# A change to a kernel

A Trainium2 kernel in raw Bass. Each change is traced through the code before it is run; then its result is given, and at the end why.

## The inputs

From the reference program:

~~~python
D_MODEL = 2048
BATCH = 1
SEQ = 256
DEPTH = 2
HEAD_DIM = 128
GRID_W = 64
BLOCK = 128
EPS = 1e-6
A_HEADS = 8
NA_ROWS = 8
NA_COLS = 16
B_Q_HEADS = 8
B_KV_HEADS = 2
AXIAL_THETA = 10000.0
C_Q_HEADS = 12
C_KV_HEADS = 4
C_WINDOW = 128
C_SIDE_BLOCKS = -(-C_WINDOW // BLOCK)
D_DILATIONS = ((128, 1), (512, 4), (2048, 16))
D_GROUPS = len(D_DILATIONS)
D_SLOTS = 4
D_Q_HEADS = D_GROUPS * D_SLOTS
ROPE_THETA = 500000.0
ROPE_DIMS = HEAD_DIM // 4
FFN_HIDDEN = ((-(-8 * D_MODEL // 3)) + 255) // 256 * 256
N_EVEN = (DEPTH + 1) // 2
N_ODD = DEPTH // 2
AB_IN = (3 * A_HEADS + B_Q_HEADS + 2 * B_KV_HEADS) * HEAD_DIM
AB_OUT = (A_HEADS + B_Q_HEADS) * HEAD_DIM
CD_IN = (C_Q_HEADS + 2 * C_KV_HEADS + D_Q_HEADS + 2 * D_SLOTS) * HEAD_DIM
CD_OUT = (C_Q_HEADS + D_SLOTS) * HEAD_DIM
kernel_name = "hybrid_natten_axial_window_dilated_encoder"
_drawn_inputs = setup_inputs
def setup_inputs(seed: int = 0) -> dict:
    key = jax.random.key(seed)
    ks = jax.random.split(key, 20)
    nrm = lambda k, shape, sc: jax.random.normal(k, shape, jnp.float32) * sc
    gain = lambda k, shape: 1.0 + 0.05 * jax.random.normal(k, shape, jnp.float32)
    return {
        "x": nrm(ks[0], (BATCH, SEQ, D_MODEL), 1.0),
        "attn_norm": gain(ks[1], (DEPTH, D_MODEL)),
        "ffn_norm": gain(ks[2], (DEPTH, D_MODEL)),
        "ab_w_in": nrm(ks[3], (N_EVEN, D_MODEL, AB_IN), D_MODEL ** -0.5),
        "ab_w_out": nrm(ks[4], (N_EVEN, AB_OUT, D_MODEL), AB_OUT ** -0.5),
        "a_q_norm": gain(ks[5], (N_EVEN, HEAD_DIM)),
        "a_k_norm": gain(ks[6], (N_EVEN, HEAD_DIM)),
        "a_rpb": nrm(ks[7], (N_EVEN, A_HEADS, 2 * NA_ROWS - 1, 2 * NA_COLS - 1), 0.5),
        "b_q_norm": gain(ks[8], (N_EVEN, HEAD_DIM)),
        "b_k_norm": gain(ks[9], (N_EVEN, HEAD_DIM)),
        "cd_w_in": nrm(ks[10], (N_ODD, D_MODEL, CD_IN), D_MODEL ** -0.5),
        "cd_w_out": nrm(ks[11], (N_ODD, CD_OUT, D_MODEL), CD_OUT ** -0.5),
        "c_q_norm": gain(ks[12], (N_ODD, HEAD_DIM)),
        "c_k_norm": gain(ks[13], (N_ODD, HEAD_DIM)),
        "c_sink": nrm(ks[14], (N_ODD, C_Q_HEADS), 0.5),
        "d_q_norm": gain(ks[15], (N_ODD, HEAD_DIM)),
        "d_k_norm": gain(ks[16], (N_ODD, HEAD_DIM)),
        "w_gate": nrm(ks[17], (DEPTH, D_MODEL, FFN_HIDDEN), D_MODEL ** -0.5),
        "w_up": nrm(ks[18], (DEPTH, D_MODEL, FFN_HIDDEN), D_MODEL ** -0.5),
        "w_down": nrm(ks[19], (DEPTH, FFN_HIDDEN, D_MODEL), FFN_HIDDEN ** -0.5),
    }
def setup_inputs(seed=0):
    import zlib
    import numpy as np
    out = dict(_drawn_inputs(seed))
    spreads = {}
    factors = {'attn_norm': 2.739,
     'a_q_norm': 5.45,
     'a_k_norm': 6.192,
     'b_q_norm': 8.0,
     'b_k_norm': 8.0,
     'c_q_norm': 8.0,
     'c_k_norm': 8.0,
     'c_sink': 8.0,
     'd_q_norm': 8.0,
     'd_k_norm': 8.0}
    for name, (base, spread) in spreads.items():
        noise = np.random.default_rng([zlib.crc32(name.encode()), seed]).standard_normal(out[name].shape)
        drawn = base * np.exp(spread * noise) if base else spread * noise
        out[name] = __import__('jax').numpy.asarray(drawn.astype(out[name].dtype))
    for name, factor in factors.items():
        out[name] = (out[name] * factor).astype(out[name].dtype)
    return out
~~~

## The kernel

This version passes the check below. Parts that the changes do not touch are left out, as marked.

~~~python
from contextlib import ExitStack
import concourse.bass as bass
from concourse import mybir
F32 = mybir.dt.float32
F32R = mybir.dt.float32r
BF16 = mybir.dt.bfloat16
ALU = mybir.AluOpType
ACT = mybir.ActivationFunctionType
AX = mybir.AxisListType
P = 128
SEQ = 256
TOK = SEQ // P
D_MODEL = 2048
FFN = 5632
DH = 128
N = 512
KC = D_MODEL // P
HC = FFN // P
XT = D_MODEL // N
HT = FFN // N
# ... lines 21 to 23 left out
RING = 4
LEAD = RING - 1
UC = 2
KU = KC // UC
assert KU % RING == 0
PAIRS = HC // 2
SEVEN = (((6, 9, 12, 15), (6, 9, 12, 15)), ((6, 9, 12, 15, 18), (3, 6, 9, 12, 15, 18)))
SEVENS = [[(d, p) for d in range(2) for p in of_layer[d]] for of_layer in SEVEN]
LOW_QUADS = len(SEVENS[0])
PLAIN_END = (16, 19)
TWIN_UNITS = [[(j, p) for p in range(end) for j in range(2)] + [(j, p) for j in range(2) for p in range(end, PAIRS)]
              for end in PLAIN_END]
# ... lines 36 to 41 stand in the diff
UP_PAIRS = KU
UP_PLAIN_END = 6
UP_UNITS = [(j, p) for p in range(UP_PLAIN_END) for j in range(2)]
UP_UNITS += [(j, p) for j in range(2) for p in range(UP_PLAIN_END, UP_PAIRS)]
UPU = len(UP_UNITS)
UP_END = [max(i for i, (tile, _) in enumerate(UP_UNITS) if tile == j) for j in range(2)]
UP_SEVEN = (2, 5)
UP_QUADS = len(UP_SEVEN)
UP_FIRST, UP_LAST = 1, HT - 1
UP_TILES = UP_LAST - UP_FIRST + 1
# ... lines 52 to 136 left out
def plan():
    ph, u, a, b, f, th = {}, 0, 0, 0, 0, 2 * XT
# ... lines 139 to 141 left out
    for layer, (tiles, items, chunks) in enumerate(((AB_TILES, AB_ITEMS, AB_CHUNKS), (CD_TILES, CD_ITEMS, CD_CHUNKS))):
# ... lines 143 to 157 left out
class Steps:
    def __init__(self, eng, sem):
        self.eng, self.sem, self.n = eng, sem, 0
    def then(self, ins):
        self.n += 1
        ins.then_inc(self.sem, 1)
        self.eng.wait_ge(self.sem, self.n)
def encoder(nc, x, attn_gain, ffn_gain, ab_w_in, ab_w_out, a_gain, a_bias, b_gain, cd_w_in, cd_w_out,
            cd_gain, cd_gain_rot, sink, w_gate, w_up, w_down, ident, ident16, masks, axial, partial, out):
    ph, mixers, n_units = plan()
    with ExitStack() as ctx:
# ... lines 169 to 199 left out
        x_res = sb("x_res", [P, TOK, D_MODEL])
        with ExitStack() as norm:
            xt_hi = sb("xt_hi", [P, KC, SEQ], F32R, c=norm)
            xt_lo = sb("xt_lo", [P, KC, SEQ], F32R, c=norm)
# ... lines 204 to 210 left out
        w_raw = sb("w_raw", [P, RING, UC, N])
# ... lines 212 to 219 left out
        stage = [stages[:, k] for k in range(4)]
# ... lines 221 to 260 left out
        ht_hi = sb("ht_hi", [P, HC, SEQ], F32R)
        ht_lo = sb("ht_lo", [P, HC, SEQ], F32R)
        cd_rot_sb = sb("cd_rot_sb", [P, 4, 2, 32])
        x_loaded = [sem(f"x_loaded{h}") for h in range(KU)]
# ... lines 265 to 278 left out
        lo_ready = sem("lo_ready")
        unit_used = sem("unit_used")
# ... lines 281 to 286 left out
        tile_split = sem("tile_split")
        x_stored = sem("x_stored")
# ... lines 289 to 317 left out
        s_summed = sem("s_summed")
        s_hi_ready = sem("s_hi_ready")
        s_ready = sem("s_ready")
        t13_summed = sem("t13_summed")
        t24_summed = sem("t24_summed")
        th_ready = sem("th_ready")
        tl_ready = sem("tl_ready")
        seven_used = sem("seven_used")
        p1_copied = sem("p1_copied")
        combined = sem("combined")
# ... lines 328 to 343 left out
        DOWN_T = ((low_t_raw[:], low_t_hi, low_t_lo), (t_raw[:], t_hi_sb[:], t_lo_sb[:]))
        DOWN_S = ((up_a_raw, up_s_raw, low_s_hi[:], low_s_lo[:]), (a_raw[:], s_raw[:], s_hi[:], s_lo[:]))
# ... lines 346 to 353 left out
        def down_sum(layer, d, p):
            return (layer + 1) * UP_SUMS + layer * LOW_QUADS + SEVENS[layer].index((d, p))
        def down_rows(layer, d, p):
            return (layer + 1) * UP_QUADS + layer * LOW_QUADS + SEVENS[layer].index((d, p))
        def down_combination(layer, d):
            return (layer + 1) * UP_TILES + layer * 2 + d
# ... lines 360 to 363 left out
        def up_combination(layer, i):
            return i + (layer * (UP_TILES + 2) - UP_FIRST)
# ... lines 366 to 427 left out
        def wait_residual(eng, layer, name, n):
            pair, use = residual_use(layer, name, n)
            eng.wait_ge(acc_free[pair], use * 2 + 2)
# ... lines 431 to 434 left out
        def split_count(layer, name, half):
            return ph[name, layer]["th"] - 2 * XT + half + 1
# ... lines 437 to 446 left out
        def _(sp):
            def load(u, slot, src, c0, n, cols, first=False):
                if not first:
                    sp.wait_ge(lo_ready, u - RING + 1)
                rows = src[c0 * P:(c0 + n) * P, cols].rearrange("(c p) n -> p c n", p=P)
                sp.dma_start(w_raw[:, slot, 0:n, :], rows).then_inc(w_loaded[slot], 16)
            def load_first(cols):
                for c, loaded in enumerate((half_loaded, w_loaded[0])):
                    sp.dma_start(w_raw[:, 0, c, :], ab_w_in[c * P:c * P + P, cols]).then_inc(loaded, 16)
                    if c == 0:
                        load_input(1)
            def load_input(h):
                cols = slice(h * UC * P, (h + 1) * UC * P)
                xv = x.rearrange("(t p) n -> p t n", p=P)
                sp.dma_start(x_res[:, :, cols], xv[:, :, cols]).then_inc(x_loaded[h], 16)
            def move_blocks(layer, v):
# ... lines 463 to 465 left out
                for i, (at, p) in enumerate(moves):
# ... lines 467 to 469 left out
                    if v == at:
                        sp.wait_ge(blocks_ready, move + 1)
                        if move:
                            sp.wait_ge(landed, 64 * move)
                        sp.dma_start(block_dram[:, :, 0:run], turn_sb[:, :, 0:run]
                                     ).then_inc(blocks_out, 16)
                    if v == at + 1:
                        sp.wait_ge(blocks_out, 16 * (move + 1))
                        if kind[0] == "k":
                            dst = keys_tensor(kind)[:, m.tiles[p][2] // 4]
                        else:
                            dst = land_sb[:]
                            done = m.finish_rank[p] if p is not None else m.finished + len(m.finish_rank)
                            if done:
                                sp.wait_ge(qk_ready, done)
                            if i == len(moves) - 1:
                                sp.wait_ge(tile_split, split_count(layer, "out", 1))
                        dst = dst.rearrange("p a t c i -> p a (t c i)")
                        for b in range(4):
                            src = block_dram[:, b, 0:run].rearrange("(a j) x -> j a x", a=4)
                            sp.dma_start(dst[32 * b:32 * b + 32], src).then_inc(landed, 64 // 4)
            def move_hidden(layer, i, v, kind):
                if v == kind[1]:
                    sp.wait_ge(blocks_ready, up_move(layer, i) + 1)
                    sp.wait_ge(landed, up_move(layer, i) * 64)
                    sp.dma_start(block_dram[:], turn_sb[:]).then_inc(blocks_out, 16)
                if v == kind[2]:
                    sp.wait_ge(blocks_out, up_move(layer, i) * 16 + 16)
                    for b in range(4):
                        rows = block_dram[:, b].rearrange("(a j) x -> j a x", a=4)
                        sp.dma_start(turn_sb[32 * b:32 * b + 32], rows).then_inc(landed, 16)
            def move_probs(v):
                m = mixers[0]
                for n in range(AB_MOVED):
                    slot, use = n % 2, n // 2
                    if v == m.write_tick(n):
                        sp.wait_ge(probs_turned, n + 1)
                        if use:
                            sp.wait_ge(probs_landed[slot], 64 * use)
                        sp.dma_start(probs_dram[slot].rearrange("p b x -> p (b x)"),
                                     turned_probs(slot)).then_inc(probs_out[slot], 16)
                    if v == m.write_tick(n) + 2:
                        sp.wait_ge(probs_out[slot], 16 * (use + 1))
                        if use:
                            sp.wait_ge(o_full, m.pv_rank[n - 2] + 1)
                        dst = ab_pt[:, slot].rearrange("p t k -> p (t k)").rearrange("p (a x) -> p a x", a=4)
                        for b in range(4):
                            rows = probs_dram[slot, :, b].rearrange("(a j) x -> j a x", a=4)
                            sp.dma_start(dst[32 * b:32 * b + 32], rows).then_inc(probs_landed[slot], 16)
            def move_d_probs(v):
                m = mixers[1]
                for n in range(4):
                    flat = d_pt[:, n].rearrange("p t k -> p (t k)")
                    if v == m.write_tick(n):
                        sp.wait_ge(d_turned, n + 1)
                        sp.dma_start(probs_dram[n % 2].rearrange("p b x -> p (b x)"), flat).then_inc(d_out, 16)
                    if v == m.write_tick(n) + 2:
                        sp.wait_ge(d_out, 16 * (n + 1))
                        if n:
                            sp.wait_ge(d_landed, 64 * n)
                        dst = flat.rearrange("p (a x) -> p a x", a=4)
                        for b in range(4):
                            rows = probs_dram[n % 2, :, b].rearrange("(a j) x -> j a x", a=4)
                            sp.dma_start(dst[32 * b:32 * b + 32], rows).then_inc(d_landed, 16)
# ... lines 534 to 543 left out
            sp.dma_start(ident_sb[:], ident).then_inc(ident_loaded, 16)
            load_input(0)
            for layer in range(2):
                m = mixers[layer]
                for p, (col, _, _) in enumerate(m.tiles):
                    for k in range(KU):
# ... lines 550 to 560 left out
                        if layer == 1 and KU <= KU * p + k < KU + len(all_masks):
                            if k == 0:
                                sp.wait_ge(ot_ready, len(mixers[0].items))
                            dst, rows = all_masks[KU * p + k - KU]
                            sp.dma_start(dst, rows).then_inc(masks_loaded, 16)
                        load(u, k % RING, w_in[layer], UC * k, UC, slice(col * N, col * N + N), first=u < RING)
                        if RING <= u < RING + len(constants) // 2:
                            for dst, src, loaded in constants[2 * (u - RING):2 * (u - RING) + 2]:
                                sp.dma_start(dst, src).then_inc(loaded, 16)
                for i, (n, k) in enumerate(OUT_UNITS):
                    move_blocks(layer, KU * len(m.tiles) + i)
                    if layer == 0:
                        move_probs(KU * len(m.tiles) + i)
                    load(ph["out", layer]["u"] + i, i % RING, w_out[layer], m.chunks[UC * k], UC,
                         slice(n * N, n * N + N))
                def up_tile(i, before, earlier):
                    for idx, (j, p) in enumerate(UP_UNITS):
# ... lines 578 to 581 left out
                        load(up_unit(layer, i, idx), idx % RING, (w_gate, w_up)[j][layer], UC * p, UC, bass.ds(i * N, N))
                for i in range(UP_FIRST + 2):
                    up_tile(i, UP_KINDS[i - 1] if i else None, UP_KINDS[i - 2] if i > 1 else None)
                with sp.Fori(0, UP_TILES - 4) as j:
                    up_tile(j + (UP_FIRST + 2), TWIN, TWIN)
                for i in range(UP_LAST - 1, HT):
                    up_tile(i, UP_KINDS[i - 1], UP_KINDS[i - 2])
                for d in range(XT // 2):
                    for i, (j, p) in enumerate(TWIN_UNITS[layer]):
                        n = 2 * d + j
# ... lines 592 to 597 stand in the diff
            def unit(u, slot, hi, lo, chunks, pair, use, first, last):
                if isinstance(u, int) and u == 0:
                    for c, chunk in enumerate(chunks):
                        pe.wait_ge(*((half_lo, 1) if c == 0 else (lo_ready, 1)))
                        for tok in range(TOK):
                            ts = slice(tok * P, tok * P + P)
                            acc = ACC[pair][:, tok, :]
                            nc.tensor.matmul(acc, hi[:, chunk, ts], w_hi[:, slot, c, :], start=c == 0, stop=False)
                            nc.tensor.matmul(acc, hi[:, chunk, ts], w_lo[:, slot, c, :], start=False, stop=False)
                            mm = nc.tensor.matmul(acc, lo[:, chunk, ts], w_hi[:, slot, c, :], start=False, stop=False)
                    mm.then_inc(unit_used, 1)
                    return
                pe.wait_ge(lo_ready, u + 1)
                for tok in range(TOK):
                    if first:
                        pe.wait_ge(acc_free[pair], use * TOK + (tok + 1 - TOK)) if use_positive(use, tok) else None
                    ts = slice(tok * P, tok * P + P)
                    for c, chunk in enumerate(chunks):
                        acc = ACC[pair][:, tok, :]
                        nc.tensor.matmul(acc, hi[:, chunk, ts], w_hi[:, slot, c, :], start=first and c == 0, stop=False)
                        nc.tensor.matmul(acc, hi[:, chunk, ts], w_lo[:, slot, c, :], start=False, stop=False)
                        end = last and c == len(chunks) - 1
                        mm = nc.tensor.matmul(acc, lo[:, chunk, ts], w_hi[:, slot, c, :], start=False, stop=end)
                    if last and tok == 0:
                        mm.then_inc(acc_done[pair], 1)
                mm.then_inc(unit_used, 1)
# ... lines 624 to 633 left out
            def attention(layer, t):
                m = mixers[layer]
                for n, (kind, h, _, at, _) in enumerate(m.items):
                    if t == at:
                        f = m.fill["p", n]
                        pe.wait_ge(probs_ready, m.head0 + n + 1)
                        pe.wait_ge(t_read[0], XT + f)
                        slot = 0 if kind == "d" else n % 3
                        transposes(lambda kt, qt: probs[:, slot, qt, kt * P:kt * P + P], 0)
                for n in m.pv:
                    kind, h, _, _, at = m.items[n]
                    if t == at:
# ... lines 646 to 650 left out
                        else:
                            pe.wait_ge(t_read[0], XT + m.fill["p", n] + 1)
# ... lines 653 to 656 left out
                        pe.wait_ge(acc_free[0], TOK * (ph["in", layer]["a"] + vp + 1))
# ... lines 658 to 685 left out
            def input_transposes(h):
                pe.wait_ge(x_loaded[h], 16)
                wait_t_free(h)
                transposes(lambda c, tok: x_res[:, tok, (2 * h + c) * P:(2 * h + c + 1) * P], h % 2)
            pe.wait_ge(warm_ready, 1)
            blank = stage[3][:, 0, :].bitcast(BF16)
            def blanks(n):
                for _ in range(n):
                    nc.tensor.matmul(psum[:, OBANK, :], blank[:, 0:P], blank[:, 0:N], start=True, stop=True)
# ... lines 695 to 697 left out
            blanks(3)
            input_transposes(1)
            for layer in range(2):
                m, pi, po, pu, pd = mixers[layer], *(ph[s, layer] for s in ("in", "out", "up", "down"))
                for p in range(len(m.tiles)):
                    for k in range(KU):
                        t = KU * p + k
                        if p == 0:
# ... lines 706 to 713 stand in the diff
                for i, (n, k) in enumerate(OUT_UNITS):
                    chunks = m.chunks[2 * k:2 * k + 2]
                    if n == 0:
                        ready = max(m.pv_rank[j] for j, (kind, h, *_) in enumerate(m.items) if CHUNK_OF[kind] + h in chunks)
                        pe.wait_ge(ot_ready, m.head0 + ready + 1)
                    pair, use = residual_use(layer, "out", n)
                    unit(po["u"] + i, i % RING, ht_hi, ht_lo, chunks, pair, use, k == 0, k == KU - 1)
                    if i < PAIR_UNITS:
                        attention(layer, KU * len(m.tiles) + i)
# ... lines 723 to 726 left out
                def own(acc, rows, p, c, tok, b_hi, b_lo, start, stop=False):
                    ts = slice(tok * P, tok * P + P)
                    return three(acc, rows[0][:, UC * p + c, ts], rows[1][:, UC * p + c, ts], b_hi, b_lo, start, stop)
                def seven_products(odd, u, slot, rows, p, sums, lows, s, rows_done, first, last):
# ... lines 731 to 736 left out
                    mm.then_inc(unit_used, 1)
                    pe.wait_ge(lo_ready, u + 2)
                    pe.wait_ge(s_ready, rows_done)
                    mm = three(bank_of(odd, 1, 0), s_hi_of[:, 3, :], s_lo_of[:, 3, :], w_hi[:, b, 1, :], w_lo[:, b, 1, :],
                               False)
                    mm.then_inc(unit_used, 1)
# ... lines 743 to 748 left out
                def up_tile(i, odd, twin, first=False):
                    for idx, (j, p) in enumerate(UP_UNITS):
                        u = up_unit(layer, i, idx)
                        if first:
                            pe.wait_ge(tile_split, split_count(layer, "out", p))
                        elif idx == 0:
                            pe.wait_ge(acc_free[0], i * TOK + TOK * (pu["a"] - 1))
                            pe.wait_ge(acc_free[1], i * TOK + TOK * (pu["b"] - 1))
                            if twin or isinstance(i, int):
                                done = up_combination(layer, i) if twin else up_combination(layer, UP_LAST + 1)
                                pe.wait_ge(combined, done + 1)
# ... lines 760 to 775 left out
                        mm.then_inc(unit_used, 1)
# ... lines 777 to 782 left out
                pe.wait_ge(combined, up_combination(layer, UP_LAST) + 2)
                def plain_unit(d, i, j, p):
                    if p == 0 and j == 0 and d:
                        pe.wait_ge(combined, down_combination(layer, d) + 1)
# ... lines 787 to 794 left out
                    mm.then_inc(unit_used, 1)
                for d in range(XT // 2):
                    for i, (j, p) in enumerate(TWIN_UNITS[layer]):
                        if d == 0:
                            pe.wait_ge(tile_split, split_count(layer, "up", p))
# ... lines 800 to 814 left out
        def _(act):
            def split(u, slot, n=UC, ring_full=True):
                act.wait_ge(w_loaded[slot], loads(u, slot))
                if ring_full:
                    act.wait_ge(unit_used, u - RING + 1)
# ... lines 820 to 824 left out
            def tok_done(pair, tok, uses, units):
                if tok == 0:
                    act.wait_ge(acc_done[pair], uses)
                else:
                    act.wait_ge(unit_used, units)
# ... lines 830 to 839 left out
            def residual_ssq(layer, name, n):
                wait_residual(act, layer, name, n)
                act.wait_ge(ssq_done, n + XT * LN_OF[name, layer])
# ... lines 843 to 861 left out
            def store(n):
                dst = out.rearrange("(t p) n -> p t n", p=P)
                for tok in range(TOK):
                    act.wait_ge(added, TOK * n + tok + 1)
                    act.dma_start(dst[:, tok, n * N:n * N + N], stage[n % 2][:, tok, :]).then_inc(stored, 16)
            def split_lower(u, slot):
                act.wait_ge(w_loaded[slot], loads(u, slot))
                act.wait_ge(unit_used, u - RING + 1)
                nc.scalar.activation(w_hi[:, slot, 1, :], w_raw[:, slot, 1, :], ACT.Copy).then_inc(hi_ready, 1)
            def sums_hi(s, half, sums):
                raw, high, _ = sums
                act.wait_ge(seven_used, s + 1)
                act.wait_ge(t13_summed if half == 0 else t24_summed, s + 1)
                two = slice(2 * half, 2 * half + 2)
                nc.scalar.activation(high[:, two, :], raw[:, two, :], ACT.Copy).then_inc(th_ready, 1)
            def rows_hi(r, high, raw, s):
                if s is not None:
                    act.wait_ge(seven_used, s + 1)
                act.wait_ge(s_summed, r + 1)
                nc.scalar.activation(high, raw, ACT.Copy).then_inc(s_hi_ready, 1)
            def twin_tiles(layer):
                _, raw, high, _ = DOWN_S[layer]
                for d in range(XT // 2):
                    for i, (j, p) in enumerate(TWIN_UNITS[layer]):
                        u = twin_unit(layer, d, i)
                        seven = p in SEVEN[layer][d]
                        if seven and j == 1:
# ... lines 889 to 893 left out
                        if seven and j == 0:
                            rows_hi(down_rows(layer, d, p), high, raw, down_sum(layer, d, p))
                            for half in range(2):
                                sums_hi(down_sum(layer, d, p), half, DOWN_T[layer])
                        if i == SEVEN_END[layer] + LEAD:
                            act.wait_ge(seven_used, down_sum(layer, d, SEVEN[layer][d][-1]) + 2)
                            if d:
                                act.wait_ge(x_combined, 2 * layer + d)
                            if d and layer == 0:
                                act.wait_ge(ssq_done, 2 + XT * LN_OF["down", 0])
                            nc.scalar.activation(stage[2][:, 0, :], seven_bank(d, 0), ACT.Copy).then_inc(p1_copied, 1)
                        if layer == 1 and d == 1 and i in (1, LEAD + 2):
                            store(0 if i == 1 else 1)
                        if layer == 0 and i == TWIN_END[0][0] + LEAD + 3:
                            residual_ssq(0, "down", 2 * d)
                        if layer == 0 and d == 1 and i == 0:
# ... lines 910 to 916 stand in the diff
                    store(3)
            def silu(layer, i, odd, twin):
                pu = ph["up", layer]
                if twin:
                    act.wait_ge(acc_free[0], i * 2 + (2 * pu["a"] + 2))
                elif i:
                    act.wait_ge(blocks_ready, up_move(layer, i - 1) + 1)
                for tok in range(TOK):
# ... lines 925 to 932 left out
            def hidden_hi(layer, i):
                act.wait_ge(landed, up_move(layer, i) * 64 + 64)
                for c in range(4):
                    dst = ht_hi[:, bass.ds(i * 4 + c, 1), :].rearrange("p c t -> p (c t)")
# ... lines 937 to 939 left out
            def finish_up(layer, i, odd, twin, idx, kind):
                if idx == (SILU_AT if twin else 1):
                    if isinstance(i, int) and i == 0:
                        act.wait_ge(rstd_ready, 2 * layer + 2)
                        act.wait_ge(x_stored, RES["down", layer] + 1)
# ... lines 945 to 976 left out
            def evacuate(layer, p):
                m, pi = mixers[layer], ph["in", layer]
                _, kind, h0 = m.tiles[p]
                if p == 0 and layer:
                    act.wait_ge(rstd_ready, 2 * layer + 1)
                    act.wait_ge(x_stored, RES["out", layer] + 1)
# ... lines 983 to 997 left out
            def scale_first():
                act.wait_ge(rstd_ready, 1)
                act.wait_ge(acc_free[0], TOK)
                act.wait_ge(x_stored, RES["out", 0] + 1)
# ... lines 1002 to 1007 left out
            def attention(layer, t):
# ... lines 1009 to 1016 left out
                for q, p in enumerate(m.qk_tiles):
                    _, kind, h0 = m.tiles[p]
                    cols = 2 * DH if kind == "kv_b" else N
                    if t == m.qk_tick(p, 0):
                        act.wait_ge(acc_free[0], 2 * (ph["in", layer]["a"] + p + 1))
# ... lines 1022 to 1050 left out
                for n, (kind, h, _, at, _) in enumerate(m.items):
                    if at is not None and t == at + 1:
                        f = m.fill["p", n]
                        act.wait_ge(t_full, 2 * XT + f + 1)
# ... lines 1055 to 1098 left out
            for layer in range(2):
                m, pi, po, pu, pd = mixers[layer], *(ph[s, layer] for s in ("in", "out", "up", "down"))
                for p in range(len(m.tiles)):
                    for k in range(KU):
# ... lines 1103 to 1127 left out
                        if layer == 1 and p == 0 and k == LEAD + 2:
                            residual_ssq(0, "down", XT - 1)
                            act.wait_ge(unit_used, pi["u"])
# ... lines 1131 to 1159 left out
            act.wait_ge(stored, 16 * TOK * (XT + 1))
        @block.vector
        def _(dve):
            step = Steps(dve, dve_step)
            nc.vector.memset(stage[3][:, 0, :], 0.0).then_inc(warm_ready, 1)
            def split(u, slot, n=UC):
                dve.wait_ge(hi_ready, u + 1)
                nc.vector.tensor_tensor(w_lo[:, slot, 0:n, :], w_raw[:, slot, 0:n, :],
                                        w_hi[:, slot, 0:n, :].bitcast(F32), ALU.subtract).then_inc(lo_ready, 1)
            def tok_done(pair, tok, uses, units):
                if tok == 0:
                    dve.wait_ge(acc_done[pair], uses)
                else:
                    dve.wait_ge(unit_used, units)
            def fill_to_xt(hi_count, bank, chunk, gain, gain_col):
                dve.wait_ge(t_hi, hi_count)
                for c in range(2):
                    hi = xt_hi[:, bass.ds(chunk + c, 1), :].rearrange("p c t -> p (c t)")
                    lo = xt_lo[:, bass.ds(chunk + c, 1), :].rearrange("p c t -> p (c t)")
                    ins = nc.vector.scalar_tensor_tensor(out=lo, in0=t_bank(bank)[:, c, :],
# ... lines 1180 to 1182 left out
            def residual_add(layer, name, n):
# ... lines 1184 to 1189 left out
                pair, use = residual_use(layer, name, n)
                for tok in range(TOK):
                    tok_done(pair, tok, use + 1, residual_units(layer, name, n))
                    acc = plain_bank(n // 2, n % 2, tok) if name == "down" else ACC[pair][:, tok, :]
                    ins = nc.vector.tensor_tensor(stage[0][:, tok, :], acc,
                                                  x_res[:, tok, bass.ds(n * N, N)], ALU.add)
                    ins.then_inc(acc_free[pair], 1)
            def turn(layer, name, n, q):
                if q == 0:
                    dve.wait_ge(t_hi, n * 2 + ph[name, layer]["th"])
                    wait_residual(dve, layer, name, n)
                    if name == "out":
                        dve.wait_ge(blocks_out, 16 * (mixers[layer].move0 + len(mixers[layer].qk_tiles) + 2))
                src = stage[0].rearrange("p t (c r j) -> p r c t j", c=4, r=4)
                dst = turn_sb[:].rearrange("p c (t q i) -> p q c t i", t=TOK, q=4)
                for r in range(4):
                    ins = nc.vector.transpose(dst[32 * r:32 * r + 32, q], src[32 * q:32 * q + 32, r])
                if q == 3:
                    ins.then_inc(turned, 1)
# ... lines 1209 to 1212 left out
            def residual_lo(layer, name, n):
# ... lines 1214 to 1218 left out
                for half in range(2):
                    dve.wait_ge(t_hi, n * 2 + (ph[name, layer]["th"] + half + 1))
                    for c in range(2 * half, 2 * half + 2):
# ... lines 1222 to 1227 left out
                        for part, src, high in parts:
                            ins = nc.vector.scalar_tensor_tensor(out=part, in0=src,
# ... lines 1230 to 1248 left out
            def hidden(layer, i, odd, twin):
# ... lines 1250 to 1255 left out
                for tok in range(TOK):
                    if not twin:
                        tok_done(1, tok, i + (pu["b"] + 1), up_unit(layer, i, UP_END[1] + 1))
                    ins = nc.vector.scalar_tensor_tensor(out=stage[2][:, tok, :],
# ... lines 1260 to 1270 left out
                    dve.wait_ge(tile_split, i * 2 + (split_count(layer, "up", 0) - 1))
                blocks(up_move(layer, i), stage[2], 4)
            def hidden_lo(layer, i):
                dve.wait_ge(landed, up_move(layer, i) * 64 + 64)
                for c in range(4):
# ... lines 1276 to 1279 left out
                    ins = nc.vector.tensor_tensor(lo, turned_chunk(c), hi.bitcast(F32), ALU.subtract)
# ... lines 1281 to 1307 left out
            def rotate_axial(which, n0, n1, n2):
# ... lines 1309 to 1311 left out
                for tok in range(TOK):
                    for s in range(2):
                        pair = "p h (a s j) -> p h a s j"
# ... lines 1315 to 1317 left out
                        ins = nc.vector.tensor_tensor(dst, src, sin.unsqueeze(1).broadcast_to([P, nh, 2, DH // 4]),
# ... lines 1319 to 1321 left out
            def rotate_partial(which, dst, n1, n0, n2):
                cos = partial_sb[:, which, 0].unsqueeze(2).broadcast_to([P, TOK, 4, 32])
                nc.vector.tensor_tensor(n1, n2, cos, ALU.mult)
                for s in range(2):
                    sin = partial_sb[:, which, 1, :, 16 * s:16 * s + 16].unsqueeze(2).broadcast_to([P, TOK, 4, 16])
                    ins = nc.vector.tensor_tensor(n0[:, :, :, 16 * s:16 * s + 16], n2[:, :, :, 16 - 16 * s:32 - 16 * s],
# ... lines 1328 to 1352 left out
            def scale_heads(layer, q, dst, src):
                nh = dst.shape[2]
                for tok in range(TOK):
                    dve.wait_ge(hrstd_ready, TOK * (mixers[layer].qk0 + q) + tok + 1)
                    r = head_rstd[:, tok, 0:nh].unsqueeze(2).broadcast_to([P, nh, DH])
                    ins = nc.vector.tensor_tensor(dst[:, tok], src[:, tok], r, ALU.mult)
                step.then(ins)
            def query_tile_work(layer, q, p, after):
# ... lines 1361 to 1364 left out
                if after == 1:
                    dve.wait_ge(acc_free[0], 2 * (ph["in", layer]["a"] + p + 1))
# ... lines 1367 to 1411 left out
            def attention(layer, t):
                m = mixers[layer]
                for n in m.pv:
                    kind, h, _, _, at = m.items[n]
                    if t == at + 1:
# ... lines 1417 to 1419 left out
                        nc.vector.tensor_tensor(by_parity(ht_lo[:, c, :], kind), o_view(kind),
                                                by_parity(ht_hi[:, c, :].bitcast(F32), kind),
                                                ALU.subtract).then_inc(ot_ready, 1)
# ... lines 1423 to 1427 left out
                for n, (kind, h, at, *_) in enumerate(m.items):
                    s = n % 4
                    if t == at + 1:
# ... lines 1431 to 1434 left out
                        if kind == "a":
                            dve.wait_ge(bias_loaded[h % 2], 16 * (h // 2 + 1))
                            b = m.banks[n][0]
                            for tok in range(TOK):
                                src = psum[:, SCORES + b, tok * SEQ:tok * SEQ + SEQ]
                                ins = nc.vector.scalar_tensor_tensor(out=logit_sb[:, n % 2, tok], in0=src,
# ... lines 1441 to 1448 left out
                        if kind in "cd":
# ... lines 1450 to 1452 left out
                            if n >= 7:
                                dve.wait_ge(t_full, 2 * XT + m.fill["p", n - 3] + 1)
# ... lines 1455 to 1472 left out
                        else:
                            ins = nc.vector.scalar_tensor_tensor(out=negmax[:, s], in0=rowmax[:, s], scalar=-1.0, in1=sr,
# ... lines 1475 to 1479 left out
                    if t == m.exp_tick(n) + 1:
# ... lines 1481 to 1483 left out
                        if kind == "d":
                            step.then(nc.vector.tensor_tensor(probs[:, 1, :, 0:P], probs[:, 1, :, 0:P],
                                                              probs[:, 1, :, P:SEQ], ALU.add))
                            for par in range(2):
                                ins = nc.vector.tensor_tensor(probs[:, 0, par, par::2], probs[:, 0, par, par::2],
# ... lines 1489 to 1510 left out
            def row_sums(r, p, rows, a_of, s_of):
                pair = slice(UC * p, UC * p + UC)
                if r:
                    dve.wait_ge(s_ready, r)
                step.then(nc.vector.tensor_tensor(a_of, rows[0][:, pair, :].bitcast(F32), rows[1][:, pair, :].bitcast(F32),
                                                  ALU.add))
                a11, a12, a21, a22 = (a_of[:, c, tok * P:tok * P + P] for tok in range(TOK) for c in range(UC))
                nc.vector.tensor_tensor(s_of[:, 2, :], a21, a11, ALU.subtract)
                step.then(nc.vector.tensor_tensor(s_of[:, 0, :], a21, a22, ALU.add))
                step.then(nc.vector.tensor_tensor(s_of[:, 1, :], s_of[:, 0, :], a11, ALU.subtract))
                nc.vector.tensor_tensor(s_of[:, 3, :], a12, s_of[:, 1, :], ALU.subtract).then_inc(s_summed, 1)
            def row_lows(r, raw, high, low):
                dve.wait_ge(s_hi_ready, r + 1)
                nc.vector.tensor_tensor(low, raw, high.bitcast(F32), ALU.subtract).then_inc(s_ready, 1)
# ... lines 1525 to 1528 left out
            def weight_sums(u, a, s, sums):
                b = (a + 1) % RING
                raw = sums[0]
                dve.wait_ge(w_loaded[a], loads(u, a))
                dve.wait_ge(w_loaded[b], loads(u + 1, b))
                dve.wait_ge(tl_ready, s * 2 + 2)
                b12, b22 = w_raw[:, b, 0, :], w_raw[:, b, 1, :]
                nc.vector.tensor_tensor(raw[:, 0, :], b12, w_raw[:, a, 0, :], ALU.subtract)
                nc.vector.tensor_tensor(raw[:, 1, :], b12, b22, ALU.subtract).then_inc(t13_summed, 1)
                dve.wait_ge(t13_summed, s + 1)
                nc.vector.tensor_tensor(raw[:, 2, :], b22, raw[:, 0, :], ALU.subtract).then_inc(t2_summed, 1)
                dve.wait_ge(t2_summed, s + 1)
                nc.vector.tensor_tensor(raw[:, 3, :], w_raw[:, a, 1, :], raw[:, 2, :], ALU.subtract).then_inc(t24_summed, 1)
                dve.wait_ge(t24_summed, s + 1)
            def sum_lows(s, sums):
                raw, high, low = sums
                for half in range(2):
                    dve.wait_ge(th_ready, s * 2 + (half + 1))
                    two = slice(2 * half, 2 * half + 2)
                    nc.vector.tensor_tensor(low[:, two, :], raw[:, two, :], high[:, two, :].bitcast(F32),
                                            ALU.subtract).then_inc(tl_ready, 1)
            def split_lower(u, b):
                dve.wait_ge(hi_ready, u + 1)
                nc.vector.tensor_tensor(w_lo[:, b, 1, :], w_raw[:, b, 1, :], w_hi[:, b, 1, :].bitcast(F32),
                                        ALU.subtract).then_inc(lo_ready, 1)
            def up_tile(layer, i, odd, twin, before, earlier=None):
                for idx, (j, p) in enumerate(UP_UNITS):
# ... lines 1556 to 1579 left out
                    if twin and j == 1 and p + 1 in UP_SEVEN:
                        if isinstance(i, int) and i == UP_FIRST:
                            dve.wait_ge(x_stored, RES["down", layer] + 1)
# ... lines 1583 to 1585 left out
            def combine(layer, d):
                def cols(j):
                    return slice((2 * d + j) * N, (2 * d + j) * N + N)
                dve.wait_ge(seven_used, down_sum(layer, d, SEVEN[layer][d][-1]) + 2)
                dve.wait_ge(x_stored, RES["down", layer] + 1)
                dve.wait_ge(p1_copied, down_combination(layer, d) + 1)
                nc.vector.tensor_tensor(x_res[:, 0, cols(0)], stage[2][:, 0, :], x_res[:, 0, cols(0)], ALU.add)
                step.then(nc.vector.tensor_tensor(stage[2][:, 1, :], seven_bank(d, 2), stage[2][:, 0, :], ALU.add))
                nc.vector.tensor_tensor(stage[3][:, 0, :], seven_bank(d, 1), stage[2][:, 1, :], ALU.add)
                step.then(nc.vector.tensor_tensor(stage[3][:, 1, :], seven_bank(d, 3), stage[2][:, 1, :], ALU.add))
                nc.vector.tensor_tensor(stage[2][:, 0, :], seven_bank(d, 1), stage[3][:, 1, :],
                                        ALU.add).then_inc(combined, 1)
                nc.vector.tensor_tensor(x_res[:, 0, cols(1)], stage[3][:, 0, :], x_res[:, 0, cols(1)], ALU.add)
                nc.vector.tensor_tensor(x_res[:, 1, cols(0)], stage[3][:, 1, :], x_res[:, 1, cols(0)], ALU.add)
                dve.wait_ge(combined, down_combination(layer, d) + 2)
                nc.vector.tensor_tensor(x_res[:, 1, cols(1)], stage[2][:, 0, :], x_res[:, 1, cols(1)],
                                        ALU.add).then_inc(x_combined, 1)
            def output_add(n):
                d, j = n // 2, n % 2
                dve.wait_ge(x_combined, d + 3)
                if d:
                    dve.wait_ge(stored, 3 * 16 * TOK)
                for tok in range(TOK):
                    tok_done(0, tok, ph["down", 1]["a"] + n + 1, twin_unit(1, d, TWIN_END[1][j]) + 1)
# ... lines 1610 to 1616 stand in the diff
                        if d == 0:
                            finish_last(layer, i)
                        if layer == 1 and d == 1 and i == LEAD - 1:
                            output_add(1)
                        if layer == 0 and d == 1 and i == LEAD - 1:
                            residual_add(0, "down", 1)
                        if layer == 0 and i == TWIN_END[0][0] + LEAD:
                            residual_add(0, "down", 2 * d)
# ... lines 1625 to 1648 stand in the diff
                if layer == 1:
                    output_add(XT - 1)
            for layer in range(2):
                m, pi, po, pu, pd = mixers[layer], *(ph[s, layer] for s in ("in", "out", "up", "down"))
                for p in range(len(m.tiles)):
                    for k in range(KU):
                        if layer == 1 and p == 0 and k == LEAD - 1:
                            residual_add(0, "down", XT - 1)
                        if layer == 0 and p == 0 and k == 0:
                            input_lo(0)
                        if layer == 0 and p == 0 and k == 0:
                            dve.wait_ge(half_hi, 1)
                            nc.vector.tensor_tensor(w_lo[:, 0, 0, :], w_raw[:, 0, 0, :], w_hi[:, 0, 0, :].bitcast(F32),
                                                    ALU.subtract).then_inc(half_lo, 1)
                            input_lo(1)
                            dve.wait_ge(hi_ready, 1)
                            nc.vector.tensor_tensor(w_lo[:, 0, 1, :], w_raw[:, 0, 1, :], w_hi[:, 0, 1, :].bitcast(F32),
                                                    ALU.subtract).then_inc(lo_ready, 1)
                            attention(layer, KU * p + k - LEAD)
                            continue
                        split(pi["u"] + KU * p + k, k % RING)
# ... lines 1670 to 1718 left out
        def _(pool):
            step = Steps(pool, pool_step)
            step.then(nc.gpsimd.memset(minus_half[:], -0.5))
            nc.gpsimd.sem_inc(x_stored, 1)
            nc.gpsimd.sem_inc(seven_used, 1)
            nc.gpsimd.sem_inc(tl_ready, 2)
            nc.gpsimd.sem_inc(combined, 1)
            nc.gpsimd.sem_inc(stored, 16 * TOK)
            def norm_rstd(ln):
                pool.wait_ge(msq_ready, ln + 1)
                step.then(nc.gpsimd.tensor_scalar(msq_eps[:], msq[:], 1.0 / D_MODEL, EPS, ALU.mult, ALU.add))
                nc.gpsimd.tensor_tensor(rstd[:, ln], msq_eps[:], minus_half[:, 0:TOK], ALU.pow).then_inc(rstd_ready, 1)
            def head_rstds(layer):
                m = mixers[layer]
                for q, p in enumerate(m.qk_tiles):
                    nh = 2 if m.tiles[p][1] == "kv_b" else 4
                    for tok in range(TOK):
                        pool.wait_ge(hssq_ready, TOK * (m.qk0 + q) + tok + 1)
                        mean, eps, dst = 1.0 / DH, EPS, head_rstd[:, tok, 0:nh]
                        if p in m.scale_rank:
                            mean, eps, dst = 1.0, DH * EPS, q_scale[:, m.scale_rank[p], tok]
                        step.then(nc.gpsimd.tensor_scalar(head_eps[:, tok, 0:nh], head_ssq[:, tok, 0:nh], mean, eps,
                                                          ALU.mult, ALU.add))
# ... lines 1742 to 1764 stand in the diff
    inv = np.exp((-np.log(theta) * np.arange(half) * (2.0 / dims))).astype(np.float32)
    ang = (pos.astype(np.float32)[:, None] * inv[None, :]).astype(np.float32).astype(np.float64)
    cos, sin = np.cos(ang), np.sin(ang)
    return (np.concatenate([cos, cos], 1).astype(np.float32), np.concatenate([-sin, sin], 1).astype(np.float32))
def kernel(**inputs):
    import numpy as np
    import concourse.bacc as bacc
    from concourse import mybir as mb
# ... lines 1773 to 1798 left out
    pair = np.stack([by_partition(pc), by_partition(psn)], 1)
# ... lines 1800 to 1829 left out
~~~

## The check

Each version is built for the chip and then run in the instruction-level simulator with its race detector on. The run must end, and the outputs must be finite and agree with the reference within bounds. A version can fail by a data race, a semaphore race, a deadlock, NaN or inf, wrong values, a read of memory that it has not written, or a refusal by the build. The simulator fills memory that was never written with NaN and refuses most reads of bytes that still belong to an earlier tile.

## Change 1, to the kernel above

~~~diff
--- before.py
+++ after.py
@@ -36,6 +36,7 @@
 TU = 2 * PAIRS
 TWIN_END = [[max(i for i, (tile, _) in enumerate(units) if tile == j) for j in range(2)] for units in TWIN_UNITS]
 SEVEN_END = [2 * of_layer[0][-1] + 1 for of_layer in SEVEN]
+TURN_AT = (2, 4, 6, 8)
 assert TU % RING == 0
 for of_layer, seven_end, ends in zip(SEVEN, SEVEN_END, TWIN_END):
     assert of_layer[0][-1] == of_layer[1][-1] and seven_end + LEAD < ends[0] + LEAD
@@ -592,6 +593,10 @@
                         if d == 0:
                             move_hidden(layer, HT - 1, i, TENTH)
                             move_hidden(layer, HT - 2, UPU + i, NINTH)
+                        if layer == 0:
+                            for q in SEVEN[0][d]:
+                                if i == 2 * q + RING:
+                                    sp.wait_ge(t24_summed, down_sum(0, d, q) + 1)
                         load(twin_unit(layer, d, i), i % RING, w_down[layer], UC * p, UC, slice(n * N, n * N + N))
         @block.tensor
         def _(pe):
@@ -706,8 +711,10 @@
                             if layer == 0:
                                 wait_read(pe, k)
                             else:
+                                if k == 0:
+                                    pe.wait_ge(combined, down_combination(0, 1) + 2)
                                 pe.wait_ge(tile_split, split_count(0, "down", k))
-                        unit(pi["u"] + t, k % RING, xt_hi, xt_lo, (2 * k, 2 * k + 1), 0, pi["a"] + p, k == 0, k == KU - 1)
+                        unit(pi["u"] + t, k % RING, xt_hi, xt_lo, (2 * k, 2 * k + 1), 0, pi["a"] + p if p else 0, k == 0, k == KU - 1)
                         if layer == 0 and p == 0 and k + 2 < KU:
                             input_transposes(k + 2)
                         attention(layer, t)
@@ -910,7 +917,7 @@
                             residual_hi(0, "down", 0)
                         if layer == 0 and d == 1 and i == LEAD + 2:
                             residual_ssq(0, "down", 1)
-                        if layer == 0 and d == 1 and i == LEAD + 3:
+                        if layer == 0 and d == 1 and i == TURN_AT[-1] + 6:
                             residual_hi(0, "down", 1)
                 if layer == 1:
                     store(2)
@@ -1610,7 +1617,6 @@
                     nc.vector.tensor_tensor(stage[j][:, tok, :], plain_bank(d, j, tok), x_res[:, tok, n * N:n * N + N],
                                             ALU.add).then_inc(added, 1)
             def twin_tiles(layer):
-                a_of, s_of, high, low = DOWN_S[layer]
                 for d in range(XT // 2):
                     for i, (j, p) in enumerate(TWIN_UNITS[layer]):
                         seven, ahead = p in SEVEN[layer][d], p + 1 in SEVEN[layer][d]
@@ -1625,24 +1631,23 @@
                         u = twin_unit(layer, d, i)
                         if not seven or j == 0:
                             split(u, i % RING)
+                        if seven and j == 0 and layer == 0:
+                            weight_sums(u, i % RING, down_sum(layer, d, p), DOWN_T[layer])
                         if seven and j == 0:
-                            row_lows(down_rows(layer, d, p), s_of, high, low)
                             sum_lows(down_sum(layer, d, p), DOWN_T[layer])
                         if seven and j == 1:
                             split_lower(u, i % RING)
-                        if ahead and j == 0:
-                            row_sums(down_rows(layer, d, p + 1), p + 1, (ht_hi, ht_lo), a_of, s_of)
-                        if ahead and j == 1:
+                        if ahead and j == 1 and layer == 1:
                             weight_sums(u + 1, (i + 1) % RING, down_sum(layer, d, p + 1), DOWN_T[layer])
                         if i == SEVEN_END[layer] + LEAD:
                             combine(layer, d)
-                        if layer == 0 and d == 1 and LEAD - 1 <= i < LEAD + 3:
-                            turn(0, "down", 1, i - LEAD + 1)
+                        if layer == 0 and d == 1 and i in TURN_AT:
+                            turn(0, "down", 1, TURN_AT.index(i))
                         if layer == 0 and 0 <= i - TWIN_END[0][0] - LEAD < 4:
                             turn(0, "down", 2 * d, i - TWIN_END[0][0] - LEAD)
                         if layer == 0 and d == 1 and i == 1:
                             residual_lo(0, "down", 0)
-                        if layer == 0 and d == 1 and i == LEAD + 4:
+                        if layer == 0 and d == 1 and i == TURN_AT[-1] + 7:
                             residual_lo(0, "down", 1)
                     if layer == 1:
                         output_add(2 * d)
@@ -1742,23 +1747,46 @@
                         nc.gpsimd.tensor_tensor(dst, head_eps[:, tok, 0:nh], minus_half[:, 0:nh],
                                                 ALU.pow).then_inc(hrstd_ready, 1)
             def keep_residual(layer, name):
-                if name == "out":
-                    for n in range(XT):
-                        wait_residual(pool, layer, name, n)
-                        nc.gpsimd.tensor_copy(x_res[:, :, n * N:n * N + N], stage[0][:]).then_inc(x_stored, 1)
-                    return
-                with pool.Fori(0, XT) as n:
-                    wait_residual(pool, layer, name, n)
-                    nc.gpsimd.tensor_copy(x_res[:, :, bass.ds(n * N, N)], stage[0][:]).then_inc(x_stored, 1)
+                for n in range(XT):
+                    keep_tile(layer, name, n)
+            def keep_tile(layer, name, n):
+                wait_residual(pool, layer, name, n)
+                nc.gpsimd.tensor_copy(x_res[:, :, n * N:n * N + N], stage[0][:]).then_inc(x_stored, 1)
+            def down_row_sums(layer, d):
+                a_of, s_of, high, low = DOWN_S[layer]
+                for p in SEVEN[layer][d]:
+                    r = down_rows(layer, d, p)
+                    pair = slice(UC * p, UC * p + UC)
+                    pool.wait_ge(tile_split, split_count(layer, "up", p))
+                    if d == 0 and p == SEVEN[layer][0][0]:
+                        pool.wait_ge(unit_used, ph["down", layer]["u"])
+                        pool.wait_ge(combined, up_combination(layer, UP_LAST) + 2)
+                    pool.wait_ge(s_ready, r)
+                    step.then(nc.gpsimd.tensor_tensor(a_of, ht_hi[:, pair, :].bitcast(F32), ht_lo[:, pair, :].bitcast(F32),
+                                                      ALU.add))
+                    a11, a12, a21, a22 = (a_of[:, c, tok * P:tok * P + P] for tok in range(TOK) for c in range(UC))
+                    nc.gpsimd.tensor_tensor(s_of[:, 2, :], a21, a11, ALU.subtract)
+                    step.then(nc.gpsimd.tensor_tensor(s_of[:, 0, :], a21, a22, ALU.add))
+                    step.then(nc.gpsimd.tensor_tensor(s_of[:, 1, :], s_of[:, 0, :], a11, ALU.subtract))
+                    nc.gpsimd.tensor_tensor(s_of[:, 3, :], a12, s_of[:, 1, :], ALU.subtract).then_inc(s_summed, 1)
+                    pool.wait_ge(s_hi_ready, r + 1)
+                    nc.gpsimd.tensor_tensor(low, s_of, high.bitcast(F32), ALU.subtract).then_inc(s_ready, 1)
             norm_rstd(0)
             head_rstds(0)
             keep_residual(0, "out")
             norm_rstd(1)
-            keep_residual(0, "down")
+            down_row_sums(0, 0)
+            keep_tile(0, "down", 0)
+            keep_tile(0, "down", 1)
+            down_row_sums(0, 1)
+            keep_tile(0, "down", 2)
+            keep_tile(0, "down", 3)
             norm_rstd(2)
             head_rstds(1)
             keep_residual(1, "out")
             norm_rstd(3)
+            down_row_sums(1, 0)
+            down_row_sums(1, 1)
 def rope_tables(pos, dims, theta):
     import numpy as np
     half = dims // 2
~~~

### Trace

1. The hunks, in order.
 - `TURN_AT = (2, 4, 6, 8)`: new constant.
 - SP, layer 0 down: wait on `t24_summed` before `load` at `i == 2 * q + RING`. Touches `w_raw`.
 - PE, layer 1 input, p=0: wait on `combined` at k=0, and use argument 0 in place of `pi["a"]`. Touches `ACC[0]`.
 - ACT: `residual_hi(0, "down", 1)` moves from i=6 to i=14.
 - DVE: down `row_sums` and `row_lows` go; layer 0 `weight_sums` moves from i=2p-1 to i=2p, after `split`; the turns go to i=2,4,6,8; `residual_lo` goes from i=7 to 15.
 - Pool: `keep_residual` is unrolled into `keep_tile`; `down_row_sums` is new, on `a_of`, `s_of`, `low`, `ht_hi`, `ht_lo`, `s_summed`, `s_ready`.

2. Does SP overwrite `w_raw` before the late `weight_sums` reads it? Layer 0, p=6: unit i=12 is slot 0, unit 13 is slot 1. DVE now runs `split(12)` (lo_ready 13), then `weight_sums`. `load(16)` into slot 0 waits only for lo_ready >= 16-4+1 = 13, which `split(12)` meets while slot 0 is still to be read. The new wait is at i=16=2*6+4, for `t24_summed >= s+1`. The t24 instruction is the last read of slot a, and the earlier reads were waited for through t13 and t2. Slot 1: `load(17)` needs lo_ready 14, from `split_lower(13)`, which DVE issues behind `weight_sums`. Last trip p=15: i=30, guarded load i=34. `PLAIN_END` 16 keeps p=15 interleaved, so i=2p holds. No overwrite.

3. Can that SP wait close a cycle? DVE at i=12 needs units 12 and 13 loaded. `load(13)` needs lo_ready 10, and SP issued it before reaching i=16. ACT performs its split for unit 12, then `rows_hi`, then `sums_hi` (t13, t24). DVE's `split(12)` needs only hi_ready, so `weight_sums` comes before any need of `th_ready`; `sum_lows` follows. `tl_ready >= 2s+2` comes from the previous sum plus Pool's initial 2. No cycle.

4. Pool row arithmetic. r starts at `down_rows(0,0,6)` = 2; layer 0 uses 2..9, layer 1 down starts at 4+8 = 12, leaving 10 and 11 for layer 1 up. Pool waits `s_ready >= r` first, so DVE's two up rows are finished before Pool increments `s_summed`. In the other direction DVE's `row_sums` has `if r: dve.wait_ge(s_ready, r)`, so DVE's r=10 follows Pool's r=9. Each value of the two semaphores therefore has one possible source.

5. Data inside one Pool row. The sum into `a_of` is stepped before `a11`..`a22` are read. `s_of[:, 0]` is stepped before `s_of[:, 1]`, and that before `s_of[:, 3]`. `s_of[:, 2]` has no increment of its own; it is issued before stepped instructions. The Trainium skill's GPSIMD page warns that consecutive Pool instructions are no barrier between cores, but every operand here keeps its own partitions, so each core meets only its own bytes. Each core is strict FIFO, and an instruction is complete when all eight are done, so a later completion implies the earlier one. ACT reads `raw` after `s_summed`; Pool writes `low` after `s_hi_ready >= r+1`.

6. Could Pool overwrite `low` while PE still multiplies with it? ACT's `rows_hi` waits `seven_used >= s+1` before incrementing `s_hi_ready`, and Pool's write to `low` waits for that. The next `a_of` write waits `s_ready >= r`, which follows all reads of the previous row. ACT overwrites `high` only after the new `s_summed`, later than Pool's read of `high`. Closed.

7. Who writes the rows Pool reads? `ht_lo` comes from DVE with `tile_split`, and its subtraction reads ACT's `ht_hi`. Pool waits `split_count(layer, "up", p)`, PE's own count for pair p. Even p=18 (half 0 of tile 9) is requested the way PE requests it. The operands it reads are fp32 views in SBUF, none in PSUM, so Pool may take them.

8. Scratch reuse on entering down: DVE formerly wrote `a_of` at i=10; Pool may now write near i=0. It waits `unit_used >= ph["down"]["u"]` (PE through with up) and `combined >= up_combination(UP_LAST)+2` (init 1 plus all up combinations). What `up_a_raw`, `up_s_raw`, `a_raw` and `s_raw` share memory with is left out; the stage traffic of the last hidden tile, run at d=0, would matter only if they overlap it. No printed line shows such an overlap.

9. Pool order against the others, layer 0. `down_row_sums(0, 0)` comes before `keep_tile(0)`. DVE does `residual_add(0)` at i=37+3=40 of d=0, after the last seven unit (31). `residual_add(1)` is at d=1, i=2; then `keep_tile(1)`, then the rows for d=1, wanted by ACT at i=12. `residual_add(2)` is at i=40, after those rows. `norm_rstd(2)` stays behind `keep_tile(3)`. In layer 1 `norm_rstd(3)` comes before the down rows, and its sum of squares precedes down. No engine waits for something Pool has queued behind it.

10. Turns. `turn(1, q=0)` at i=2 waits `t_hi` from ACT's `residual_hi(0)` at i=0. The last quarter at i=8 increments `turned`; ACT uses it at 14, and DVE's `residual_lo` at 15 waits for `t_hi`. `stage[0]` is not rewritten until i=40. Seven work at 12..13 runs between; whether `turn_sb` shares bytes with `DOWN_T[0]` is left out, and no printed line suggests it. ACT reaches 14 with nothing of DVE's work beyond its `weight_sums` at 12, so no cycle arises.

11. PE, layer 1, p=0. Use 0 gives threshold 0*2+(tok-1) <= 0, so no `acc_free` wait. In layer 0 `pi["a"]` is 0 anyway. Are banks still being read? `combined` must reach `down_combination(0,1)+2` = 11+2 = 13: init 1, ten up, two down, so the value is reachable and means that the seven banks of d=1 were read. `p1_copied` covers ACT's copy, since `combine` waited for it. If `ACC[0]` is instead n=2's plain pair, unit 0 waits for its `lo_ready`, issued on DVE after `residual_add(2)` at i=40; the Trainium skill gives VectorE as strict FIFO. Only `residual_add(3)` at k=2 can run beside PE, reading `plain_bank(1, 1, tok)`. The definition of that bank is left out; a clash needs it to be in `ACC[0]`.

12. Do counts get confused? `ACC[0]` of p=0 cannot finish before k=7 passes `tile_split` for half 7, which needs `residual_add(3)`. So `acc_done` and `acc_free` from p=0 follow n=3's, and the waits at p=1 keep their meaning. DVE reaches `residual_add(3)` at k=2, while PE needs n=3's split only from k=6; no deadlock.

13. Weighing. The slot reuse, Pool handover and Pool order close on printed waits. The riskiest new access is PE's write of `ACC[0]` beside `residual_add(3)`; the seven banks are closed by `pe.wait_ge(combined, down_combination(0, 1) + 2)`, while separation from n=3's bank rests on an unseen definition. The second risk is scratch sharing at the early Pool writes, guarded by the `unit_used` and `combined` waits. No fault follows from the printed lines; the forecast is a pass.

Verdict before the run: it passes the check (chance of passing: 77 in 100).

### Result

The version passed the check.

## Why change 1 passed

A near version failed with a data race:

~~~text
RaceCondition: Single-core race (core 0)
WRITE(w_raw) without proper synchronization with prior op READ(w_raw) which is DVE instruction #837, but this WRITE is only synchronized with DVE instructions through #836. The current op is SDMA packets on HWDGE queue of SP (qSPDynamicHW) engines 0,1,2,3,4,5,6,7,8,9,10,11,12,13,14,15 (#470 on engine 0).
Prior Instruction I-15154 : DVE TensorTensor wait:S[tl_ready]>=42 out=[dt.float32@low_t_raw_set:[[2048, 128], [1, 512]]] in=[dt.float32@w_raw_set+1024:[[4096, 128], [1, 512]], dt.float32@w_raw_set:[[4096, 128], [1, 512]]] op=AluOpType.subtract 
[cut]
~~~

From that version to this one:

~~~diff
--- before.py
+++ after.py
@@ -594,4 +594,8 @@
                             move_hidden(layer, HT - 1, i, TENTH)
                             move_hidden(layer, HT - 2, UPU + i, NINTH)
+                        if layer == 0:
+                            for q in SEVEN[0][d]:
+                                if i == 2 * q + RING:
+                                    sp.wait_ge(t24_summed, down_sum(0, d, q) + 1)
                         load(twin_unit(layer, d, i), i % RING, w_down[layer], UC * p, UC, slice(n * N, n * N + N))
         @block.tensor
~~~

Moving layer 0's `weight_sums` from i=2p-1 to i=2p puts it behind `split(u, i % RING)`. Earlier, and still in layer 1, the sums preceded that split on DVE's in-order queue, so the split's `lo_ready` covered their reads too. Now, for p=6, `split` at i=12 raises `lo_ready` to the relative 13 that the load at i=16 asks for (16-4+1), while slot 0 is still to be read by the sums.

The added SP lines close this. At `i == 2 * q + RING` SP waits `t24_summed >= down_sum(0, d, q) + 1`. That increment sits on the last read of slot a, and DVE's `t13_summed` and `t2_summed` waits place the earlier reads before it. Slot b is released by `split_lower`, issued later.

The near version lacks only those lines. Its message names a DVE subtract of `w_raw_set` from `w_raw_set+1024`, which is `b12` minus `w_raw[:, a, 0, :]` with a=0, b=1. SP's write is synchronised through #836 while the read is #837, so the known order stops one instruction short, likely at the split. `tl_ready>=42` gives s=20, which is the p=6 sum if `UP_SUMS` is 20; its value is left out. The deciding rule comes from code and message: here a ring slot that DVE reads last may be reloaded only after SP is ordered behind that last read, for example by a wait for an increment on it or on a later DVE compute instruction.

On a chip. No chip run of this version is shown, and a pass in the simulator leaves that open.

The trace in hindsight. The forecast was right. Step 2 decided it: it found that `load(16)` waits only for 13, met by `split(12)`, and closed the gap with `t24_summed`; the near version's race is exactly that gap. Recounted: last trip i=30 with guarded load i=34, rows 2..9 and 12, `combined` 11 and 13, `TWIN_END` 37, turns ending at 8. Steps 8, 10 and 11 rested on left-out lines: scratch placement, `turn_sb` against `DOWN_T[0]`, and `plain_bank`. The pass settles in the simulator that none of these races there, not how the memory is laid out. Step 13 ranked the `ACC[0]` write above the slot reuse, which is where the near version broke.

To carry over. When a reader of a ring slot is moved behind the instruction whose increment frees that slot, check that the reloading queue also waits for an increment on or after the moved reader's last read.
